# A change to a kernel

A Trainium2 kernel in raw Bass. Each change is traced through the code before it is run; then its result is given, and at the end why.

## The inputs

From the reference program:

~~~python
D_MODEL = 1024
BATCH = 1
SEQ = 256
DEPTH = 1
D_MIX = D_MODEL
HEAD_DIM = 64
D_RWKV = D_MIX // 2
D_NSA = D_MIX - D_RWKV
RWKV_HEADS = D_RWKV // HEAD_DIM
NSA_Q_HEADS = D_NSA // HEAD_DIM
NSA_KV_HEADS = 2
NSA_GROUP = NSA_Q_HEADS // NSA_KV_HEADS
D_KV = NSA_KV_HEADS * HEAD_DIM
LORA_W = 64
LORA_A = 64
LORA_G = 128
RWKV_SIZES = (D_RWKV, D_RWKV, D_RWKV, LORA_W, LORA_A, LORA_G)
N_RWKV_COLS = sum(RWKV_SIZES)
CMP_BLOCK = 32
CMP_STRIDE = 16
CMP_HIDDEN = 256
SEL_BLOCK = 64
SEL_TOPK = 16
WINDOW = 512
Q_BLOCK = 128
NSA_SIZES = (D_NSA, D_KV, D_KV, D_KV, D_KV, D_KV, D_KV, 3 * NSA_Q_HEADS)
N_NSA_COLS = sum(NSA_SIZES)
N_IN = N_RWKV_COLS + N_NSA_COLS
D_FF = -(-8 * D_MODEL // (3 * 256)) * 256
NORM_EPS = 1e-6
GN_EPS = 64e-5
NEG = -1e30
BIG = 1e30
DEPTH_2 = 2
EPS = 1e-6
BLOCK_Q = 128
D_FF_2 = 2816
GLA_HEADS = 4
GLA_DK = 64
GLA_DV = 128
GLA_GATE_RANK = 16
GLA_GATE_NORMALIZER = 16.0
GLA_CHUNK = 64
FOX_HEADS = 8
FOX_DH = 64
DSA_HEADS = 16
DSA_DH = 64
def setup_inputs(seed=0):
    out = dict(first_inputs(seed))
    for name, value in second_inputs(seed + 1).items():
        if name != "x":
            out[name + "_2"] = value
    return out
def setup_inputs(seed=0):
    import zlib
    import numpy as np
    out = dict(_drawn_inputs(seed))
    spreads = {}
    factors = {'rwkv_k_k': 2.725,
     'rwkv_lnx_w': 2.933,
     'rwkv_lnx_b': 4.095,
     'nsa_pe_k': 5.528,
     'gla_b_gate_2': 5.475,
     'gla_norm_g_2': 3.893,
     'mla_kv_norm_g_2': 8.0,
     'final_norm_g_2': 2.73}
    for name, (base, spread) in spreads.items():
        noise = np.random.default_rng([zlib.crc32(name.encode()), seed]).standard_normal(out[name].shape)
        drawn = base * np.exp(spread * noise) if base else spread * noise
        out[name] = __import__('jax').numpy.asarray(drawn.astype(out[name].dtype))
    for name, factor in factors.items():
        out[name] = (out[name] * factor).astype(out[name].dtype)
    return out
~~~

## The kernel

This version passes the check below. Parts that the changes do not touch are left out, as marked.

~~~python
from contextlib import ExitStack
import numpy as np
import concourse.bass as bass
from concourse import mybir
F32 = mybir.dt.float32
F32R = mybir.dt.float32r
U8 = mybir.dt.uint8
ALU = mybir.AluOpType
ACT = mybir.ActivationFunctionType
AX = mybir.AxisListType
P = 128
T, D = 256, 1024
# ... lines 13 to 30 left out
CONSTS = [("ident", P), ("neg_half", 2 * 16), ("gain_c", 10 * KC),
# ... lines 32 to 43 left out
IN_ITEMS = ([("col", 0), ("col", 1)] + [("col", b) for b in range(2, 6)] + [("zw", j) for j in range(4)]
            + [("za", j) for j in range(4)] + [("g", j) for j in range(4)] + [("col", b) for b in range(6, 22)]
            + [("tok", 0), ("tok", 1), ("gate", 0)])
EVEN_ITEMS = ([("small", 0)] + [("col", b) for b in range(4)] + [("gz", 0), ("gz", 1)]
              + [("tok", t, n) for n in range(3) for t in range(TT)] + [("col", b) for b in range(12, 24)])
# ... lines 49 to 59 left out
RWKV_UNITS = 16
QUADS = RWKV_UNITS // 4
LAST_LEVEL = (LEVELS - 2) * QUADS
HALF_FROM = 3 * QUADS
def build(nc, x_in, wstream, gains, consts_in, masks_in, scratch, out):
    ctx = ExitStack()
    with ctx:
        at = {}
        def sb(name, shape, dt=F32):
            at[name] = nc.sbuf_base
            return ctx.enter_context(nc.sbuf_tensor(name, shape, dt))
        def over(name, shape, under, skip=0):
            return nc.alloc_sbuf_tensor_at(name, shape, F32R, offset=at[under] + 4 * skip)
        names = ("x0_loaded x1_loaded first_loaded consts_loaded masks_loaded masks_ready gain0 gain1 land0 land1 "
                 "land2 land3 free0 free1 free2 free3 a_step v_step g_step ss_ready rstd_ready diag_ready x_done "
# ... lines 75 to 81 stand in the diff
                 "gla_k go_ready f_ps gla_ready c_ss c_rs c_n c_ps c_ev w_ps w_ev dbias_ready idx_ps idx_relu idx_acc sel_ready t5_ps t5_sb t5_out "
                 "t5_in stored").split()
        s = {n: ctx.enter_context(nc.semaphore(n)) for n in names}
        x = sb("x", [P, TT, D])
        xn = sb("xn", [P, TT, D])
        uT = sb("uT", [P, KC, T])
        yT = sb("yT", [P, KC, T])
        inh = sb("inh", [P, KC * 3 * P])
        gb = inh[:, 0:2 * D].rearrange("p (a b) -> p a b", b=D)
        sb("gate_r", [P, 2 * KC * 24])
        ring = sb("ring", [P, RING, SLOT])
        ffb = sb("ffb", [P, 4, T])
        cst = sb("cst", [P, NCONST])
        msk = sb("msk", [P, MASKS], U8)
        small = sb("small", [P, 256])
        WK = 20480
        wk = sb("wk", [P, WK])
        ps = [ctx.enter_context(nc.psum_tensor(f"ps{i}", [P, 512], F32)) for i in range(8)]
        def C(name, lo=0, hi=None):
            o, n = COL[name]
            return cst[:, o + lo:o + (n if hi is None else hi)]
        def W(off, *shape):
            n = int(np.prod(shape))
            a = wk[:, off:off + n]
            if len(shape) == 2:
                a = a.rearrange("p (a b) -> p a b", b=shape[1])
            if len(shape) == 3:
                a = a.rearrange("p (a b c) -> p a b c", b=shape[1], c=shape[2])
            return a
        ident = C("ident")
# ... lines 112 to 115 left out
        w_h = {"even": [over(f"even_h{i}", [P, KC, 3 * P], "wk", o) for i, o in enumerate((17408, 9728))],
# ... lines 117 to 158 left out
        A_PAIRS = {("tok", 0): 0, ("tok", 1): 1, ("gate", 0): 2}
# ... lines 160 to 189 left out
        def att_units(kind):
            units = []
            for t in range(TT):
                K, tk = P * (t + 1), slice(t * P, (t + 1) * P)
                if kind == "nsa":
# ... lines 195 to 206 left out
                if kind == "fox":
# ... lines 208 to 212 left out
                if kind == "dsa":
# ... lines 214 to 226 left out
        fsum_r = [over(f"fox_sum{i}", [P, T], "wk", 8704 + T * i) for i in range(2)]
        head_r = over("fox_head", [P, 8], "wk", 8448)
# ... lines 229 to 258 left out
        USED = {"in": [{"col": [it[1]], "tok": [22, 23] if it[1] else []}.get(it[0], []) for it in IN_ITEMS],
                "even": [[] for _ in EVEN_ITEMS], "odd": [[] for _ in ODD_ITEMS]}
        LOOK = {"in": 3, "even": 6, "odd": 6}
        for n, it in enumerate(EVEN_ITEMS):
            if it[0] == "col":
                USED["even"][n] = [it[1]]
            if it[0] == "tok" and it[1] == 1:
                USED["even"][n] = [[4, 5], [6, 7, 8], [9, 10, 11]][it[2]]
        for n, it in enumerate(ODD_ITEMS):
# ... lines 268 to 271 left out
        PB = {"in": 0, "even": BLOCKS["in"], "odd": BLOCKS["in"] + BLOCKS["even"]}
# ... lines 273 to 275 left out
        for k, items in (("in", IN_ITEMS), ("even", EVEN_ITEMS), ("odd", ODD_ITEMS)):
# ... lines 277 to 279 left out
        for k, items in (("in", IN_ITEMS), ("even", EVEN_ITEMS), ("odd", ODD_ITEMS)):
            for n in range(len(items)):
                late = n - {"in": len(items), "even": EVEN_ITEMS.index(("col", 12)), "odd": ODD_ITEMS.index(("q", 4))}[k]
# ... lines 283 to 295 left out
        PROJ_OF = {0: "in", 4: "even", 7: "odd"}
# ... lines 297 to 308 left out
        kind_slot = {"in": "w_in", "even": "even_in", "odd": "odd_in"}.get
        LOOPS = (FC - 6) // 4
        @block.sync
        def _(sp):
            for t in range(TT):
                sp.dma_start(x[:, t, :], x_in[t * P:(t + 1) * P, :]).then_inc(s[f"x{t}_loaded"], 16)
            cols = lambda a, lo, hi: a.rearrange("p (k f) -> p k f", k=KC)[:, :, lo:hi]
            for i in range(RING):
                if i == 0:
                    sp.dma_start(cols(ring[:, 0, :], 0, P), cols(wstream[0], 0, P)).then_inc(s["block0_loaded"], 16)
# ... lines 319 to 342 left out
        def _(pe):
            def land(i):
                pe.wait_ge(s[f"land{i % RING}"], 16 * (i // RING + 1))
            def mm(o, l, r, start=True, stop=True):
                return pe.matmul(o, l, r, start=start, stop=stop, skip_group_check=True)
            def x_T(n, t, c0, c1):
                for c in range(c0, c1):
                    last = pe.transpose(xT_at(n, t, c), x[:, t, c * P:(c + 1) * P], ident)
# ... lines 351 to 356 left out
            def warm_up():
                pe.wait_ge(s["scan_in"], 2)
# ... lines 359 to 373 left out
            def by_arrival(n, part):
                for k in range(KC):
                    pe.wait_ge(s["uT_hi"], 16 * TN[n] + 8 + k + 1)
                    for a in range(2):
                        part(k, a, 0)
                for k in range(KC):
                    pe.wait_ge(s["uT_lo"], 16 * TN[n] + 8 + k + 1)
                    last = part(k, 0, 1)
                return last
            PASSES = [(0, 0), (1, 0), (0, 1)]
            def gate_up(j, between=None):
                for m in range(2):
                    if m and between:
                        between()
# ... lines 388 to 459 left out
            def piece(o, j):
# ... lines 461 to 463 left out
                if o == 1:
                    if j == 0:
                        pe.wait_ge(s["item_ev"], IB["even"] + EVEN_ITEMS.index(("col", 11 + 1)))
                    else:
                        pe.wait_ge(s["y_lo"], Y0[o] + j)
                    for i in range(4):
                        k, t = half - c0 + i // 2, i % 2
                        last = pe.transpose(ps[bank][:, i * P:(i + 1) * P], src[:, t, k * P:(k + 1) * P], ident)
# ... lines 472 to 477 left out
                for c in range(4):
                    k = 4 * half - c0 + c
                    last = pe.transpose(ps[bank][:, c * P:(c + 1) * P], src[:, t, k * P:(k + 1) * P],
                                        C("reverse") if o == 2 else ident)
                last.then_inc(s["oT_ps"], 1)
            def out_proj(o, b):
# ... lines 484 to 486 left out
                def part(c, t, half):
# ... lines 488 to 494 left out
                if o == 0:
# ... lines 496 to 498 left out
                    for half in range(2):
                        if half:
                            pe.wait_ge(s["y_ev"], 2)
                        for c in range(2):
                            part(c, 0, half)
                    pe.wait_ge(s["wo_lo"], 3)
                    for half in range(2):
                        part(2, 0, half)
                    pe.wait_ge(s["y_lo"], 3)
                    for c in range(3):
                        part(c, 1, 0)
                        part(c, 1, 1).then_inc(s["op_chunk"], 1)
                        if c == 1:
                            rwkv_T(1)
                for c in range(3 if o == 0 else 0, KC):
# ... lines 514 to 520 left out
                    for t, half in PARTS[0:3]:
                        if o == 0 and c == 4 and t:
                            pe.wait_ge(s["y_lo"], 4)
                        last = part(c, t, half)
# ... lines 525 to 528 left out
                    if c < 5:
                        part(c, 1, 1).then_inc(s["op_chunk"], 1)
# ... lines 531 to 533 left out
                part(5, 1, 1).then_inc(s["op_chunk"], 1)
                part(6, 1, 1).then_inc(s["op_chunk"], 1)
                first_T(NORM_AFTER_OUT[o], 1)
                part(7, 1, 1).then_inc(s["op_chunk"], 1)
# ... lines 538 to 543 left out
                return ps[ITEM_BANK[q]]
            def parts(kind, blk):
                pe.wait_ge(s["lo_blk"], PB[kind] + blk + 1)
                i = (BASE[kind_slot(kind)] + blk // 3) % RING
                return w_h[kind][blk // 3 % 2], ring_r[:, i, :].rearrange("p (k f) -> p k f", k=KC)
            def col_split(kind, bank, blk, norm=None, between={}):
                w, f = parts(kind, blk), blk % 3 * P
                if norm is not None:
                    def part(k, a, b):
                        return mm(bank[:, 0:T], w[a][:, k, f:f + P], uT_r[b][:, k, :], k == 0 and not a and not b,
                                  k == KC - 1 and b == 1)
                    return by_arrival(norm, part)
                for k in range(KC):
                    if k in between:
                        between[k]()
                    for n, (a, b) in enumerate(PASSES):
# ... lines 560 to 570 stand in the diff
                return last
            def freed(n, i):
                pe.wait_ge(s["item_ps"], n)
                pe.sem_inc(s[f"free{i % RING}"], 1)
            def w_in():
                b = BASE["w_in"]
                for n, it in enumerate(IN_ITEMS):
                    q = IB["in"] + n
                    bank = item(q)
                    if it[0] == "col":
                        last = col_split("in", bank, it[1], None if n else 0)
                    elif it[0] in ("zw", "za", "g"):
                        if it == ("zw", 0):
                            pe.wait_ge(s["consts_loaded"], 16)
                            pe.wait_ge(s["lora_in"], 3)
                        src = {"zw": "w2", "za": "a2", "g": "g2"}[it[0]]
                        last = mm(bank[:, 0:T], C(src, it[1] * P, (it[1] + 1) * P), tg if it[0] == "g" else td)
                    elif it[0] == "tok":
                        last = tok_split("in", bank, 23, it[1], P, 3 * P)
# ... lines 590 to 596 left out
                    if (it[0] == "col" and it[1] % 3 == 2) or it == ("tok", 1):
                        freed(q + 1, b + 7 if it[0] == "tok" else b + it[1] // 3)
# ... lines 599 to 621 left out
            def rwkv_tok(bank, src, t):
                for c in range(4):
                    last = pe.transpose(bank[:, c * P:(c + 1) * P], src[:, c, t * P:(t + 1) * P], ident)
                last.then_inc(s["tok_ps"], 1)
            def rwkv_A(p):
                t, c, k = p // 4, p % 4, p // 2
                tk = slice(t * P, (t + 1) * P)
                if p == 0:
                    pe.wait_ge(s["ab_ready"], 1)
                    pe.wait_ge(s["tok_ev"], 2)
                    pe.wait_ge(s["bonus_read"], 1)
# ... lines 633 to 637 left out
                for h, r in enumerate(rows_):
                    mm(ps[h][:, 256:512], kT_[r, c, tk], arT[r, c, t, :]).then_inc(s["A_ps"], 1)
                if k and p % 2 == 0:
                    pe.wait_ge(s["M_ready"], k)
                for h, r in enumerate(rows_):
                    mm(ps[2 + h][:, p % 2 * P:(p % 2 + 1) * P], arT[r, c, t, 0:P], bT[r, c, tk]
                       ).then_inc(s["Mm_ps"], 1)
            def rwkv():
                pe.wait_ge(s["A_read"], RWKV_UNITS)
                i = 0
                for q in range((LEVELS - 1) * QUADS):
# ... lines 649 to 656 left out
                    if q == 0:
                        pe.wait_ge(s["tok_ev"], 4)
# ... lines 659 to 678 left out
                    if 1 <= q <= LAST_LEVEL:
                        if q >= 2:
                            pe.wait_ge(s["Mt_ready"], q - 1)
                        for j in range(4):
                            last = pe.transpose(ps[2][:, j * P:(j + 1) * P], Mm[:, 4 * ((q - 1) % QUADS) + j, :], ident)
# ... lines 684 to 732 left out
            def nsa(i):
# ... lines 734 to 752 left out
                if 2 <= i < n + 2:
                    u, a = i - 2, units[i - 2]
                    pe.wait_ge(s["p_ready"], u + 1)
                    for k in range(0, a["K"], P):
                        w = min(P, a["K"] - k)
                        last = pe.transpose(ps[5][0:w, k:k + P], nPp[:, u % 3, k:k + w], ident)
                    last.then_inc(s["pT_ps"], 1)
            def rwkv_T(t):
# ... lines 761 to 763 left out
                for c in range(4):
                    last = pe.transpose(ps[(2, 7)[t]][:, c * P:(c + 1) * P], ytok[:, t, c * P:(c + 1) * P], ident)
                last.then_inc(s["ynT_ps"], 1)
            def gla_T(t):
                pe.wait_ge(s["yn_ready"], 2 + t + 1)
                pe.wait_ge(s["item_ev"], IB["even"] + len(EVEN_ITEMS) - 2 + t)
                for c in range(4):
                    last = pe.transpose(ps[4 + t][:, c * P:(c + 1) * P], ogla[:, t, c * P:(c + 1) * P], ident)
# ... lines 772 to 793 left out
            def compress_T():
                for n in range(2):
                    for half in range(2):
                        last = pe.transpose(ps[6 + n][:, half * 48:half * 48 + 47],
                                            hrow[0:47, n, half * P:(half + 1) * P], ident[0:47, 0:47])
                last.then_inc(s["cmp_hT"], 1)
            def compress_out():
# ... lines 801 to 810 left out
                for t in range(TT):
                    last = pe.transpose(ps[7][:, t * 24:(t + 1) * 24], glT[0:24, t * P:(t + 1) * P], ident[0:24, 0:24])
                last.then_inc(s["gates_ps"], 1)
            def fox(i):
                units, b = UN["fox"], UB["fox"]
                n = len(units)
                if i < n:
                    u, a = b + i, units[i]
                    pe.wait_ge(s["item_ev"], IB["even"] + EVEN_ITEMS.index(("col", 13 + 2 * (i // 4))) + 1)
# ... lines 820 to 835 left out
                if 2 <= i < n + 2:
# ... lines 837 to 839 left out
                    for k in range(0, a["K"], P):
                        last = pe.transpose(ps[2][:, k:k + P], fPp[:, u % 3, k:k + P], ident)
                    last.then_inc(s["pT_ps"], 1)
            def dsa(i):
# ... lines 844 to 855 left out
                lag = 3 if i <= LAG_FROM else 4
                if i >= 3 and i != LAG_FROM + 1:
                    u, a = b + i - lag, units[i - lag]
                    pe.wait_ge(s[f"pT_ev{u % 2}"], (u - b) // 2 + 1)
                    if i - lag in (16, 24):
                        pe.wait_ge(s["o_ready"], u // 8 - 1)
                    for k in range(0, a["K"], P):
                        last = mm(ps[(3, 7)[u // 8 % 2]][:, u % 8 * HD:(u % 8 + 1) * HD], fPT[u % 2][:, k:k + P],
                                  a["v"][k // P], k == 0, k + P >= a["K"])
                    last.then_inc(s["o_ps"], 1)
                if 2 <= i < n + 2:
                    u, a = b + i - 2, units[i - 2]
                    pe.wait_ge(s["p_ready"], u + 1)
                    if i == LAG_FROM + 1:
                        pe.wait_ge(s["pT_ev1"], 8)
# ... lines 871 to 884 stand in the diff
                    q = IB["even"] + n
                    bank = item(q)
                    if it[0] == "small":
                        pe.wait_ge(s["small_lo"], 1)
                        def part(k, a, b_):
                            return mm(bank[0:40, 0:T], w_small[a][:, 40 * k:40 * k + 40], uT_r[b_][:, k, :],
                                      k == 0 and not a and not b_, k == KC - 1 and b_ == 1)
                        last = by_arrival(4, part)
                    elif it[0] == "gz":
                        if it[1] == 0:
                            pe.wait_ge(s["item_ev"], IB["even"] + 1)
                        last = mm(bank[:, 0:T], C("gla_gate", it[1] * P, (it[1] + 1) * P)[0:16, :], gsm[0:16, :])
                    elif it[0] == "col":
                        st = fox_steps(it)
# ... lines 899 to 906 stand in the diff
                    if it in GLA_AFTER:
                        gla(GLA_AFTER[it])
                    if st := fox_steps(it):
# ... lines 910 to 915 stand in the diff
                    c, r = h // 2, HD * (h % 2)
                    last = mm(ps[h % 2][:, c * P:(c + 1) * P], gkd[r:r + HD, c, tk], gqd[r:r + HD, c, tk])
                last.then_inc(s["A_ps"], 1)
            def gla_y(t):
                tk = slice(t * P, (t + 1) * P)
                pe.wait_ge(s["A_read"], RWKV_UNITS + t + 1)
                if t:
                    pe.wait_ge(s["s_ev"], 2)
                    pe.wait_ge(s["y_ev"], 3)
                for h in range(4):
                    o = ps[3][:, h * P:(h + 1) * P]
                    if t:
                        mm(o, gqd[:, h // 2, tk], gS[:, h // 2, (h % 2) * P:(h % 2 + 1) * P], True, False)
                    last = mm(o, gA[:, h, :], evtok[:, t, h * P:(h + 1) * P], not t, True)
                last.then_inc(s["y_ps"], 1)
            def gla(stage):
                if stage == 0:
                    pe.wait_ge(s["gla_k"], 1)
                    for c in range(2):
                        last = pe.transpose(ps[2][:, c * P:(c + 1) * P], gkd[:, c, 0:P], ident)
                    last.then_inc(s["tok_ps"], 1)
                    gla_A(0)
                if stage == 1:
                    pe.wait_ge(s["item_ev"], IB["even"] + EVEN_ITEMS.index(("col", 12)))
                    gla_y(0)
                    pe.wait_ge(s["tok_ev"], 5)
# ... lines 942 to 948 left out
            def odd_in():
# ... lines 950 to 959 left out
                for n, it in enumerate(ODD_ITEMS):
# ... lines 961 to 964 left out
                    elif it[0] == "qi":
                        blk = it[1]
                        last = col_split("odd", bank, 3 + blk)
                    elif it[0] == "q":
                        blk = 4 + it[1]
# ... lines 970 to 973 left out
                        last = col_split("odd", bank, 3 + blk, between=steps)
                    elif it[0] == "ckv":
                        last = tok_split("odd", bank, 2, it[1], P, 3 * P)
# ... lines 977 to 1000 left out
                    if it[0] in ("qi", "q") and blk % 3 == 2:
                        freed(q + 1, b + 1 + blk // 3)
                    if it == ("kh", 7) or it == ("vh", 1, 1):
                        freed(q + 1, b_ukv if it[0] == "kh" else b_ukv + 1)
                    if it == ("qi", 0):
                        pe.wait_ge(s["item_ev"], IB["odd"] + ODD_ITEMS.index(("small", 0)) + 1)
                        for t in range(TT):
                            last = pe.transpose(ps[2][:, 8 * t:8 * t + 8], wcol[0:8, t * P:(t + 1) * P], ident[0:8, 0:8])
                        last.then_inc(s["w_ps"], 1)
                    if it == ("qi", 3):
                        pe.wait_ge(s["c_n"], 1)
                        for c in range(2):
                            for t in range(TT):
                                last = pe.transpose(ps[3][:, c * T + t * P:c * T + (t + 1) * P],
                                                    ckv[:, t, c * P:(c + 1) * P], ident)
# ... lines 1016 to 1047 left out
        def _(act):
# ... lines 1049 to 1053 left out
            def squares(n):
                parts = {2: [(0, 0, D), (1, 0, D)], 3: [(0, 0, D), (1, 0, 512), (1, 512, D)],
                         4: [(t, lo, lo + 512) for t in range(TT) for lo in (0, 512)]}[SQ_PARTS[n]]
                sums = ss4 if SQ_PARTS[n] == 4 else ss3 if n == 3 else ss
                for i, (t, lo, hi) in enumerate(parts):
# ... lines 1059 to 1062 left out
                    else:
                        act.wait_ge(s["x_done"], 4 * SUM[n] + 2 * t + (1 if hi == 512 else 2))
                    A(act.activation(xn[:, 0, lo:hi], (xg2 if n == 3 else x)[:, t, lo:hi], ACT.Square, scale=D ** -0.5,
# ... lines 1066 to 1072 left out
            def norm(n):
                if n in (0, 4, 7):
# ... lines 1075 to 1079 left out
                    for blk in range(1, LOOK[PROJ_OF[n]]):
                        hi_block(PROJ_OF[n], blk)
# ... lines 1082 to 1093 left out
            def hi_block(kind, blk):
                i = BASE[kind_slot(kind)] + blk // 3
                if i == 0 and blk == 0:
                    act.wait_ge(s["block0_loaded"], 16)
                else:
                    act.wait_ge(s[f"land{i % RING}"], 16 * (i // RING + 1))
                f = blk % 3 * P
                act.copy(w_h[kind][blk // 3 % 2][:, :, f:f + P],
                         slot(i).rearrange("p (k f) -> p k f", k=KC)[:, :, f:f + P]).then_inc(s["hi_blk"], 1)
            def hi_after(kind, n):
                for blk in USED[kind][n]:
                    if blk + LOOK[kind] < BLOCKS[kind]:
                        hi_block(kind, blk + LOOK[kind])
# ... lines 1107 to 1117 left out
            def ffn(f, norm):
                q = FC * f
                def step(c, r=0, rr=0):
# ... lines 1121 to 1126 left out
                    elif f == 1 and c == FC - 2:
                        hi_block("even", 0)
# ... lines 1129 to 1154 left out
            def w_in():
                act.wait_ge(s["rest_ready"], 2)
                for n, it in enumerate(IN_ITEMS):
# ... lines 1158 to 1200 left out
                    elif name == "tok":
# ... lines 1202 to 1208 left out
                    if it == ("col", 17):
                        for t in range(TT):
                            act.wait_ge(s["tok_ps"], t + 1)
                            A(act.copy(vtok[t], ps[t][:, :]), "tok_ev")
                    if name == "col" and 14 <= j < 18:
                        if j == 14:
                            act.wait_ge(s["csm_ready"], 1)
                            act.wait_ge(s["masks_ready"], 1)
                            act.wait_ge(s["pads_ready"], 3)
                        decays(j - 14)
                A(act.activation(glT[0:24, :], glT[0:24, :], ACT.Sigmoid), "gates_ready")
            def decays(c):
                for t in range(TT):
                    tk = slice(t * P, (t + 1) * P)
                    i = 2 * c + t
                    for o, src, sc, b0 in ((E1, cs, -DECAY, 32), (E2, cs, DECAY, 40), (E3, csp, -DECAY, 32)):
                        act.activation(o[:, c, tk], src[:, c, tk], ACT.Exp, scale=sc,
                                       bias=small[:, b0 + i:b0 + i + 1]).then_inc(s["e_ready"], 1)
                if c == 3:
                    act.activation(small[:, 48:52], small[:, 52:56], ACT.Exp, scale=-DECAY).then_inc(s["e_ready"], 1)
            def rwkv():
                for n in range(2):
                    act.wait_ge(s["tok_ps"], 3 + n)
                    A(act.copy(bktok[:, n, :], ps[6 + n][:, :]), "tok_ev")
# ... lines 1233 to 1376 left out
                if 2 <= i < n + 2 and i % 2 == 0:
                    u, a = b + i - 2, units[i - 2]
                    act.wait_ge(s["pT_ps"], u + 1)
                    if i >= 4:
                        act.wait_ge(s["o_ps"], u - 1)
                    act.copy(fPT[0][:, 0:a["K"]], ps[pT_bank(i - 2)][:, 0:a["K"]]).then_inc(s["pT_ev0"], 1)
            def even_in():
                for n, it in enumerate(EVEN_ITEMS):
                    q = IB["even"] + n
                    st = fox_steps(it)
                    if st:
                        fox(st[0])
                    act.wait_ge(s["item_ps"], q + 1)
                    if it == ("col", 23):
                        piece(1, 0)
# ... lines 1392 to 1397 stand in the diff
                        A(act.activation(gz[:, it[1], :], bank, ACT.Identity, bias=C("gla_b", it[1], it[1] + 1)),
                          "item_ev")
                    elif it[0] == "col":
                        j = it[1]
                        if j < 2:
                            A(act.mul(gqT[:, j, :], bank, HD ** -0.5), "item_ev")
                        elif j < 4:
                            A(act.copy(gkT[:, j - 2, :], bank), "item_ev")
                        elif j >= 20:
                            A(act.copy(goT[:, j - 20, :], bank), "item_ev")
                        elif j % 2 == 0:
                            A(act.mul(fqT[:, (j - 12) // 2, :], bank, HD ** -0.5), "item_ev")
                        else:
                            if j == 13:
                                act.wait_ge(s["pads_ready"], 5)
# ... lines 1413 to 1416 left out
                    else:
                        _, t, w = it
                        lo, nn = (0, 256) if w == 0 else (256 + 384 * (w - 1), 384)
                        A(act.copy(evtok[:, t, lo:lo + nn], bk[:, 0:nn]), "item_ev")
                    if st:
                        fox(st[1])
                    hi_after("even", n)
                    if it == ("gz", 1):
                        log_gates()
                    if it == ("tok", 1, 1):
# ... lines 1427 to 1439 left out
            def gla_decays():
                act.wait_ge(s["gk_cs"], 1)
                for c in range(2):
                    for t in range(TT):
                        tk = slice(t * P, (t + 1) * P)
                        i = 2 * c + t
                        act.activation(gE1[:, c, tk], gcs[:, c, tk], ACT.Exp, scale=1 / 16.0,
                                       bias=small[:, 64 + i:65 + i]).then_inc(s["e_ready"], 1)
                        act.activation(gE2[:, c, tk], gcs[:, c, tk], ACT.Exp, scale=-1 / 16.0,
                                       bias=small[:, 72 + i:73 + i]).then_inc(s["e_ready"], 1)
                act.activation(small[:, 80:82], small[:, 84:86], ACT.Exp, scale=1 / 16.0).then_inc(s["e_ready"], 1)
            def gla(stage):
                if stage == 0:
                    act.wait_ge(s["tok_ps"], 5)
                    A(act.copy(gkt, ps[2][:, 0:256].rearrange("p (c n) -> p c n", c=2)), "tok_ev")
# ... lines 1455 to 1457 left out
            def odd_in():
                for n, it in enumerate(ODD_ITEMS):
# ... lines 1460 to 1478 left out
                    elif it[0] == "ki":
                        act.wait_ge(s["pads_ready"], 6)
# ... lines 1481 to 1489 left out
                    elif it[0] == "kh":
                        if j == 0:
                            act.wait_ge(s["pads_ready"], 8)
# ... lines 1493 to 1515 left out
            act.wait_ge(s["scan_in"], 2)
# ... lines 1517 to 1547 left out
        def _(gp):
            cnt = {}
            def G(ins, name="g_step"):
                cnt[name] = cnt.get(name, 0) + 1
                ins.then_inc(s[name], 1)
                gp.wait_ge(s[name], cnt[name])
            def rsqrt(o, i, scale, eps, name):
                n = i.shape[1]
                G(gp.tensor_scalar(o, i, scale, eps, ALU.mult, ALU.add))
                G(gp.tensor_tensor(o, o, C("neg_half", 0, n), ALU.pow), name)
            def norm(n):
                o = rstd(n)
                gp.wait_ge(s["ss_ready"], SQ0[n] + 1)
                if SQ_PARTS[n] == 4:
                    for t in range(TT):
                        gp.wait_ge(s["ss_ready"], SQ0[n] + 2 * t + 1)
                        G(gp.tensor_scalar(small[:, 9:10], ss4[2 * t], 1.0, 1e-6, ALU.mult, ALU.add))
                        gp.wait_ge(s["ss_ready"], SQ0[n] + 2 * t + 2)
                        G(gp.tensor_tensor(o[:, t:t + 1], ss4[2 * t + 1], small[:, 9:10], ALU.add))
                        G(gp.tensor_tensor(o[:, t:t + 1], o[:, t:t + 1], C("neg_half", 0, 1), ALU.pow), "rstd_ready")
# ... lines 1568 to 1573 left out
                else:
                    G(gp.tensor_scalar(small[:, 9:10], ss[1], 1.0, 1e-6, ALU.mult, ALU.add))
                    gp.wait_ge(s["ss_ready"], SQ0[n] + 3)
                    G(gp.tensor_tensor(o[:, 1:2], ss[2], small[:, 9:10], ALU.add))
                    G(gp.tensor_tensor(o[:, 1:2], o[:, 1:2], C("neg_half", 0, 1), ALU.pow), "rstd_ready")
            G(gp.memset(raw[:, :, 0:1], 0.0), "scan_in")
            G(gp.memset(zk[:, 2, :], 0.0), "scan_in")
            G(gp.memset(zv[:, 2, :], 0.0), "scan_in")
            gp.wait_ge(s["first_loaded"], 16)
            G(gp.tensor_scalar(mu_rest, C("mu"), -1.0, 1.0, ALU.mult, ALU.add), "rest_ready")
            G(gp.tensor_scalar(k_a_rest, C("k_a"), -1.0, 1.0, ALU.mult, ALU.add), "rest_ready")
            norm(0)
            gp.wait_ge(s["masks_loaded"], 16)
            G(gp.tensor_copy(msk[:], W(10240, MASKS)), "masks_ready")
            for k in (ksT, kwT, kcT[:]):
                G(gp.memset(k, 0.0), "pads_ready")
            G(gp.memset(Sst, 0.0))
            gp.wait_ge(s["shift_ready"], 14)
            eye = ident.unsqueeze(1).to_broadcast([P, 4, P])
            for k in range(QUADS):
                G(gp.tensor_copy(Mm[:, 4 * k:4 * k + 4, :], eye), "eye_ready")
            gp.wait_ge(s["ab_ready"], 1)
            for k in range(QUADS):
                G(gp.tensor_copy(Mt[:, 4 * k:4 * k + 4, :], eye), "eye_ready")
                if k == 3:
                    gp.wait_ge(s["item_ps"], IB["in"] + len(IN_ITEMS))
                G(gp.memset(AA4[k], 0.0), "id_ready")
            gp.wait_ge(s["bonus_read"], 1)
            for c in range(4):
                G(gp.tensor_scalar(pv[:, c, :], pv[:, c, :], C("lnx_b", c, c + 1), None, ALU.add), "pv_ready")
            for t in range(TT):
                gp.wait_ge(s["var_ready"], t + 1)
                rsqrt(small[:, 96 + 8 * t:104 + 8 * t], small[:, 112 + 8 * t:120 + 8 * t], 1.0 / HD, 64e-5, "grs_ready")
            norm(1)
            gp.wait_ge(s["gain0"], 16)
            for i, (t, half) in enumerate(PARTS):
                hs = slice(half * 512, (half + 1) * 512)
                gp.wait_ge(s["x_done"], 4 * SUM[2] + i + 1)
                G(gp.tensor_tensor(xg2[:, t, hs], x[:, t, hs], gb[:, 0, hs], ALU.mult), "xg2_ready")
            norm(2)
            G(gp.tensor_tensor(small[:, 10:12], rstd(2), rstd(2), ALU.mult))
            for t in range(TT):
                o = rstd(3)[:, t:t + 1]
                gp.wait_ge(s["ss_ready"], SQ0[3] + t + 1)
# ... lines 1618 to 1623 stand in the diff
            G(gp.memset(gS, 0.0), "id_ready")
            for t in range(TT):
                gp.wait_ge(s["var_ready"], 2 + t + 1)
                rsqrt(small[:, 128 + 4 * t:132 + 4 * t], small[:, 136 + 4 * t:140 + 4 * t], 1.0 / P, 1e-6, "grs_ready")
            norm(5)
            norm(6)
            norm(7)
            G(gp.memset(kiT, 0.0), "pads_ready")
            G(gp.memset(khT[0], 0.0), "pads_ready")
            gp.wait_ge(s["xT_ps"], 6 * TN[7] + 6)
            G(gp.memset(khT[1], 0.0), "pads_ready")
            gp.wait_ge(s["c_ss"], 2)
            rsqrt(small[:, 90:92], small[:, 88:90], 1.0 / 256, 1e-6, "c_rs")
            gp.wait_ge(s["t5_in"], 16)
            for i, a in enumerate(UN["dsa"]):
# ... lines 1639 to 1642 left out
                G(gp.tensor_tensor(dbias[:, i % 4, 0:K], a["t5"], a["sel"], ALU.add), "dbias_ready")
# ... lines 1644 to 1646 left out
        def _(v):
            cnt = {}
            def V(ins, name="v_step"):
                cnt[name] = cnt.get(name, 0) + 1
                ins.then_inc(s[name], 1)
                v.wait_ge(s[name], cnt[name])
            def spread(n, r):
                for t in range(TT):
                    v.wait_ge(s["rstd_ready"], 2 * n + t + 1)
                    V(v.tensor_scalar(diag[:, t, :], ident, r[:, t:t + 1], None, ALU.mult), "diag_ready")
# ... lines 1657 to 1687 left out
            def lo_block(kind, blk):
                i = (BASE[kind_slot(kind)] + blk // 3) % RING
                v.wait_ge(s["hi_blk"], PB[kind] + blk + 1)
                f = blk % 3 * P
                view = lambda r: r[:, i, :].rearrange("p (k f) -> p k f", k=KC)[:, :, f:f + P]
                v.tensor_tensor(view(ring_r), view(ring), w_h[kind][blk // 3 % 2][:, :, f:f + P].bitcast(F32),
# ... lines 1694 to 1717 left out
            def ffn(f, scale):
                q = FC * f
                def step(c, r=0):
# ... lines 1721 to 1739 left out
                    elif f == 1 and c == FC - 2:
                        lo_block("even", 0)
# ... lines 1742 to 1764 left out
            def w_in():
                v.wait_ge(s["scan_in"], 3)
# ... lines 1767 to 1795 left out
                V(v.tensor_tensor(small[:, 52:56], small[:, 52:56], cs[:, :, 191], ALU.add), "csm_ready")
# ... lines 1797 to 1823 left out
                v.wait_ge(s["tok_ps"], 2)
                for c in range(2):
                    V(v.tensor_tensor(pv[:, 2 * c:2 * c + 2, :], ps[2 + c][:, :].rearrange("p (a b) -> p a b", a=2),
                                      pv[:, 2 * c:2 * c + 2, :], ALU.mult), "bonus_read" if c else "v_step")
                lo_block("in", 19)
                arv = arT.rearrange("p c t (w n) -> p c t w n", w=2)
                for c in range(4):
                    v.wait_ge(s["e_ready"], 6 * c + 6)
# ... lines 1832 to 1840 left out
                v.wait_ge(s["e_ready"], 25)
                V(v.tensor_tensor(kT_, kp, E2, ALU.mult), "ab_ready")
            def rwkv():
                for u in range(RWKV_UNITS):
                    k = u // 4
                    if u % 4 == 0:
                        v.wait_ge(s["id_ready"], k + 1)
                        v.wait_ge(s["eye_ready"], QUADS + k + 1)
                    v.wait_ge(s["A_ps"], u + 1)
                    V(v.copy_predicated(Mt[:, u, :], mask(LEVELS), ps[u % 2][:, 0:P]))
                    V(v.copy_predicated(AA4[k][:, u % 4, :], msk[:, 0:512], ps[u % 2][:, :]), "A_read")
                    if u % 4 == 3:
                        v.wait_ge(s["Mm_ps"], 4 * (k + 1))
                        for par in range(2):
                            V(v.copy_predicated(Mm[:, 4 * k + par:4 * k + 4:2, :],
                                                mask(0).unsqueeze(1).to_broadcast([P, 2, P]),
# ... lines 1857 to 1859 left out
                for q in range((LEVELS - 1) * QUADS):
# ... lines 1861 to 1867 left out
                    if q < HALF_FROM:
                        V(v.copy_predicated(Mm[:, qs, :], mask(lv).unsqueeze(1).to_broadcast([P, 4, P]),
                                            ps[1][:, :].rearrange("p (u n) -> p u n", u=4)), "M_ready")
                    elif q < LAST_LEVEL:
                        new = ps[1][:, 0:256].rearrange("p (u j n) -> p u j n", u=4, n=1 << lv)
                        V(v.copy_predicated(Mm[:, qs, :].rearrange("p u (j w n) -> p u j w n", w=2, n=1 << lv)[:, :, :, 0, :],
                                            blocks(mask(lv), q)[:, :, 0, :].unsqueeze(1).to_broadcast(list(new.shape)), new),
# ... lines 1875 to 1890 left out
                for hh in range(2):
                    r = slice(hh * HD, (hh + 1) * HD)
                    V(v.tensor_tensor(Sst[r, :, hh * HD:(hh + 1) * HD],
                                      ps[2][r, :].rearrange("p (c n) -> p c n", c=4)[:, :, hh * HD:(hh + 1) * HD],
                                      small[r, 48:52].unsqueeze(2).to_broadcast([HD, 4, HD]), ALU.mult),
# ... lines 1896 to 1910 left out
            def nsa_result(g):
# ... lines 1912 to 1917 left out
                r = rden.unsqueeze(2).to_broadcast([P, 8, HD])
# ... lines 1919 to 1933 left out
            def rwkv_var(t):
# ... lines 1935 to 1939 left out
                V(v.scalar_tensor_tensor(yv, mean.unsqueeze(2).to_broadcast([P, 8, HD]), -1.0 / HD, yv,
# ... lines 1941 to 1943 left out
            def rwkv_norm(t):
                v.wait_ge(s["grs_ready"], t + 1)
                yv = ytok[:, t, :].rearrange("p (h n) -> p h n", h=8)
                V(v.tensor_tensor(yv, yv, small[:, 96 + 8 * t:104 + 8 * t].unsqueeze(2).to_broadcast([P, 8, HD]),
# ... lines 1948 to 1968 left out
            def fox_result(g):
# ... lines 1970 to 1972 left out
                V(v.tensor_tensor(ofox[:, :, 256 * g:256 * (g + 1)].rearrange("p t (h n) -> p h t n", h=4),
                                  ps[3][:, :].rearrange("p (h t n) -> p h t n", h=4, t=TT),
                                  pair(rden).to_broadcast([P, 4, TT, HD]), ALU.mult), "o_ready")
# ... lines 1976 to 1992 left out
            def dsa_result(g):
# ... lines 1994 to 1996 left out
                V(v.tensor_tensor(odsa[:, g // 2, g % 2 * 512:(g % 2 + 1) * 512].rearrange("p (h n) -> p h n", h=8),
                                  ps[(3, 7)[g % 2]][:, :].rearrange("p (h n) -> p h n", h=8),
                                  rden.unsqueeze(2).to_broadcast([P, 8, HD]), ALU.mult), "o_ready")
            def piece(o, j):
                v.wait_ge(s["y_hi"], Y0[o] + j + 1)
                if PIECES[o][j] is None:
                    ins = v.tensor_tensor(uT_r[1][:, 0:4, :], yT[:, 0:4, :], uT_r[0][:, 0:4, :].bitcast(F32),
                                          ALU.subtract)
                elif PIECES[o][j] in range(TT):
                    tk = slice(PIECES[o][j] * P, (PIECES[o][j] + 1) * P)
                    ins = v.tensor_tensor(uT_r[1][:, 0:4, tk], yT[:, 0:4, tk], uT_r[0][:, 0:4, tk].bitcast(F32),
                                          ALU.subtract)
                else:
# ... lines 2010 to 2013 left out
                    ins = v.tensor_tensor(uT_r[1][at_], ps[bank][:, :].rearrange("p (c n) -> p c n", c=n),
# ... lines 2015 to 2032 left out
                    w_lo(o, b, c)
                    if c >= 6:
                        lo_a(FFN_AFTER_OUT[o], c - 6)
                residual(1.0, NORM_AFTER_OUT[o], "op_chunk", KC * o + KC)
            def even_in():
                for blk in range(1, 10):
                    lo_block("even", blk)
                v.wait_ge(s["item_ev"], IB["even"] + EVEN_ITEMS.index(("gz", 1)) + 1)
                V(v.tensor_scalar(gmn, gz, 0.0, None, ALU.min))
                V(v.tensor_scalar(fmn[0:8, :], fz[0:8, :], 0.0, None, ALU.min))
                v.wait_ge(s["gk_ab"], 1)
                V(v.tensor_tensor(gmn, gmn, gab, ALU.subtract))
                V(v.tensor_tensor(fmn[0:8, :], fmn[0:8, :], fab[0:8, :], ALU.subtract))
                for t in range(TT):
                    V(v.tensor_tensor_scan(fsum[0:8, t * P:(t + 1) * P], C("ones")[0:8, :],
                                           fmn[0:8, t * P:(t + 1) * P],
                                           fsum[0:8, t * P - 1:t * P] if t else 0.0, ALU.mult, ALU.add),
                      "v_step")
# ... lines 2051 to 2057 stand in the diff
                        V(v.tensor_tensor_scan(gcs[:, c, tk], C("ones"), gmn[:, c, tk], 0.0, ALU.mult, ALU.add))
                mid = gcs.rearrange("p c (t n) -> p (c t) n", t=2)
                V(v.tensor_scalar(small[:, 64:68], mid[:, :, 63], -1 / 16.0, None, ALU.mult))
                V(v.tensor_scalar(small[:, 72:76], mid[:, :, 63], 1 / 16.0, None, ALU.mult))
                V(v.tensor_tensor(small[:, 84:86], gcs[:, :, 127], gcs[:, :, 63], ALU.subtract))
                V(v.tensor_tensor(small[:, 84:86], small[:, 84:86], gcs[:, :, 191], ALU.add), "gk_cs")
                for blk in range(10, 15):
                    lo_block("even", blk)
                v.wait_ge(s["f_ps"], 1)
                for c in range(4):
                    two = ps[c][:, :].rearrange("p (a b) -> p a b", a=2)
                    V(v.tensor_tensor(fbias[1][:, 2 * c:2 * c + 2, :], two,
                                      C("causal").unsqueeze(1).to_broadcast([P, 2, T]), ALU.add))
                    V(v.tensor_tensor(fbias[0][:, 2 * c:2 * c + 2, :], two[:, :, 0:P],
                                      C("causal", P, T).unsqueeze(1).to_broadcast([P, 2, P]), ALU.add))
                v.wait_ge(s["e_ready"], 25 + 9)
                V(v.tensor_tensor(gqd, gqT, gE1, ALU.mult))
                V(v.tensor_tensor(gkd, gkT, gE2, ALU.mult), "gla_k")
                for blk in range(15, 18):
                    lo_block("even", blk)
                v.wait_ge(s["id_ready"], 6)
                gla_A(0)
                lo_block("even", 18)
# ... lines 2081 to 2089 left out
                lo_block("even", 19)
                beside = {0: lambda: lo_block("even", 20), 1: lambda: lo_block("even", 21), 2: lambda: gla_var(0),
                          3: lambda: lo_block("even", 22), 4: lambda: gla_var(1), 5: lambda: lo_block("even", 23),
# ... lines 2093 to 2104 left out
            def gla_A(t):
                v.wait_ge(s["A_ps"], RWKV_UNITS + t + 1)
                if t:
                    v.wait_ge(s["y_ps"], 3)
                for par in range(2):
                    V(v.copy_predicated(gA[:, par:4:2, :], msk[:, P:2 * P].unsqueeze(1).to_broadcast([P, 2, P]),
# ... lines 2111 to 2118 left out
            def gla_norm(t):
                v.wait_ge(s["grs_ready"], 3 + t)
                yv = ogla[:, t, :].rearrange("p (h n) -> p h n", h=4)
                V(v.tensor_tensor(yv, yv, small[:, 128 + 4 * t:132 + 4 * t].unsqueeze(2).to_broadcast([P, 4, P]),
# ... lines 2123 to 2129 left out
            def odd_in():
                for blk in range(1, 7):
                    lo_block("odd", blk)
# ... lines 2133 to 2155 left out
                for blk in range(7, 13):
                    lo_block("odd", blk)
# ... lines 2158 to 2229 left out
def lay_out(i):
# ... lines 2231 to 2281 left out
    c = {
        "ident": np.eye(P), "gain_c": gain_c, "reverse": np.eye(P)[::-1], "pair_ones": np.kron(np.eye(2), np.ones((HD, HD))), "ones": np.ones((P, P)),
# ... lines 2284 to 2309 left out
def kernel(**inputs):
# ... lines 2311 to 2314 left out
    args = {n: nc.dram_tensor(n, a.shape, F32, kind="ExternalInput").ap() for n, a in arrays.items()}
    scratch = nc.dram_tensor("t5_row", (16, 384), F32, kind="Internal").ap()
    out = nc.dram_tensor("out_dram", (T, D), F32, kind="ExternalOutput").ap()
# ... lines 2318 to 2320 left out
~~~

## The check

Each version is built for the chip and then run in the instruction-level simulator with its race detector on. The run must end, and the outputs must be finite and agree with the reference within bounds. A version can fail by a data race, a semaphore race, a deadlock, NaN or inf, wrong values, a read of memory that it has not written, or a refusal by the build. The simulator fills memory that was never written with NaN and refuses most reads of bytes that still belong to an earlier tile.

## Change 1, to the kernel above

~~~diff
--- before.py
+++ after.py
@@ -75,7 +75,7 @@
                  "g23_ready xg_ready xg2_ready out0_ready out1_ready xT_ps acc_done bc_ps bc_ready gu_gate gu_ps gs_ready us_ready silu_ready h_mul h_hi h_ready down_done hi_a hi_b lo_a lo_b hi_blk lo_blk "
                  "small_hi small_lo gate_hi gate_lo uT_hi uT_lo rwkv_ready y_hi y_lo wo_hi wo_lo op_chunk "
                  "item_ps item_ev shift_ready lora_in rest_ready raw_in raw_free kk_sq a_scaled n2_ps kk_clamped kk_sqrt kk_inv inv_ps kk_scaled kk_ready rk_ready bon_ps "
-                 "bonus_read pads_ready eye_ready csm_ready e_ready scan_in block0_loaded ab_ready tok_ps tok_ev id_ready A_ps Mm_ps "
+                 "bonus_read pads_ready eye_ready csm_ready fox_clear e_ready scan_in block0_loaded ab_ready tok_ps tok_ev id_ready A_ps Mm_ps "
                  "A_read P_ps P_ev dM_ps M_ready MT_ps Mt_ready rhs_ps rhs_ev sa_ps sa_ev y_ps y_late s_ps y_ev pv_ready s_ev var_ready "
                  "grs_ready yn_ready ynT_ps ynT_ev cmp_z cmp_h cmp_row cmp_hT cmp_hact cmp_kv cmp_ready "
                  "gates_ready gates_ps gate_tok S_ps max_ready p_ready pT_ps npT_ev pT_ev0 pT_ev1 o_ps o_ready oT_ps gk_ab gk_cs "
@@ -560,11 +560,9 @@
                         last = mm(bank[:, 0:T], w[a][:, k, f:f + P], uT_r[b][:, k, :],
                                   k == 0 and n == 0, k == KC - 1 and n == 2)
                 return last
-            def tok_split(kind, bank, blk, t, lo, hi, between=None):
+            def tok_split(kind, bank, blk, t, lo, hi):
                 w = parts(kind, blk)
                 for k in range(KC):
-                    if between:
-                        between(k)
                     for n, (a, b) in enumerate(PASSES):
                         last = mm(bank[:, 0:hi - lo], uT_r[b][:, k, t * P:(t + 1) * P], w[a][:, k, lo:hi],
                                   k == 0 and n == 0, k == KC - 1 and n == 2)
@@ -871,14 +869,6 @@
                     for k in range(0, a["K"], P):
                         last = pe.transpose(ps[pT_bank(i - 2)][:, k:k + P], fPp[:, u % 3, k:k + P], ident)
                     last.then_inc(s["pT_ps"], 1)
-            def fox_sums(h):
-                if h == 0:
-                    pe.wait_ge(s["gk_cs"], 1)
-                for part in range(2):
-                    last = mm(ps[h // 2][:, h % 2 * T:(h % 2 + 1) * T], head_r[0:8, h:h + 1].to_broadcast([8, P]),
-                              fsum_r[part][0:8, :], part == 0, part == 1)
-                if h == 7:
-                    last.then_inc(s["f_ps"], 1)
             def even_in():
                 b = BASE["even_in"]
                 for n, it in enumerate(EVEN_ITEMS):
@@ -899,8 +889,7 @@
                         last = col_split("even", bank, it[1], between={KC // 2: lambda: fox(st[0])} if st else {})
                     else:
                         _, t, w = it
-                        last = tok_split("even", bank, 5 + 3 * w, t, 0 if w else P, 3 * P,
-                                         fox_sums if it == ("tok", 0, 2) else None)
+                        last = tok_split("even", bank, 5 + 3 * w, t, 0 if w else P, 3 * P)
                     last.then_inc(s["item_ps"], 1)
                     if (it[0] == "col" and it[1] % 3 == 2) or (it[0] == "tok" and it[1] == 1):
                         freed(q + 1, b + 1 + it[2] if it[0] == "tok" else b + it[1] // 3)
@@ -910,6 +899,14 @@
                         fox(st[1])
                     if it == ("col", 21):
                         piece(1, 0)
+                    if it == ("tok", 1, 1):
+                        pe.wait_ge(s["gk_cs"], 1)
+                        for h in range(8):
+                            for part in range(2):
+                                last = mm(ps[h // 2][:, h % 2 * T:(h % 2 + 1) * T],
+                                          head_r[:, h:h + 1].to_broadcast([P, P]), fsum_r[part][:, :],
+                                          part == 0, part == 1)
+                        last.then_inc(s["f_ps"], 1)
             def gla_A(t):
                 tk = slice(t * P, (t + 1) * P)
                 for h in range(4):
@@ -1392,6 +1389,7 @@
                     bk = ps[ITEM_BANK[q]]
                     bank = bk[:, 0:T]
                     if it[0] == "small":
+                        act.wait_ge(s["fox_clear"], 1)
                         A(act.copy(gsm[0:16, :], bk[0:16, 0:T]))
                         A(act.activation(fz[0:8, :], bk[32:40, 0:T], ACT.Identity, bias=C("fox_b")[0:8, :]), "item_ev")
                     elif it[0] == "gz":
@@ -1618,6 +1616,7 @@
                 G(gp.tensor_tensor(o, ss3[t], small[:, 10 + t:11 + t], ALU.mult))
                 rsqrt(o, o, 1.0, 1e-6, "rstd_ready")
             norm(4)
+            G(gp.memset(W(8448, 3 * T), 0.0), "fox_clear")
             for k in fkT:
                 G(gp.memset(k, 0.0), "pads_ready")
             G(gp.memset(gA, 0.0), "id_ready")
@@ -2051,7 +2050,7 @@
                 V(v.tensor_scalar(fsum_r[0][0:8, :], fsum[0:8, :], -1.0, None, ALU.mult))
                 V(v.scalar_tensor_tensor(fsum_r[1][0:8, :], fsum[0:8, :], -1.0, fsum_r[0][0:8, :].bitcast(F32),
                                          ALU.mult, ALU.subtract))
-                V(v.tensor_copy(head_r[0:8, :], ident[0:8, 0:8]))
+                V(v.tensor_copy(head_r[:, :], ident[:, 0:8]))
                 for c in range(2):
                     for t in range(TT):
                         tk = slice(t * P, (t + 1) * P)
~~~

### Trace

1. The hunks, in order.
- Names: adds semaphore `fox_clear`.
- `tok_split`: loses the `between` argument and its call.
- `fox_sums(h)` is removed. It held the wait on `gk_cs` 1, sixteen matmuls with K=8 into `ps[0..3]`, and the `f_ps` increment.
- PE `even_in`: the `tok_split` call no longer passes `fox_sums`.
- PE `even_in`: after item `("tok", 1, 1)`, a wait on `gk_cs` 1, sixteen matmuls with K=128 from `head_r[:, h:h + 1]` and `fsum_r[part][:, :]` into `ps[h // 2]`, then `f_ps`.
- ACT `even_in`: item `small` waits on `fox_clear` 1.
- GpSimd: `memset(W(8448, 3 * T), 0.0)` after `norm(4)`, incrementing `fox_clear`.
- VectorE: the `head_r` copy grows from `[0:8, :]` to all 128 partitions of `ident[:, 0:8]`.

2. Item order. `EVEN_ITEMS` runs: n=0 small; n=1..4 col 0..3; n=5, 6 gz; n=7 `("tok",0,0)`, 8 `("tok",1,0)`, 9 `("tok",0,1)`, 10 `("tok",1,1)`, 11 `("tok",0,2)`, 12 `("tok",1,2)`; n=13.. col 12..23. The sums ran inside item 11, one head per k. They now run in one block just after item 10 and before item 11. The removed block's single wait, `gk_cs` 1, returns in the new block, and `f_ps` still gets one increment. The `in` and `odd` calls of `tok_split` that are printed pass six arguments, which fits the new signature.

3. Can the earlier `gk_cs` wait close a cycle? VectorE reaches `gk_cs` after `lo_block("even", 1..9)`, `item_ev` for n=6, and `gk_ab` 1. The lo blocks need `hi_blk` up to block 9. With `LOOK["even"]` = 6, `norm(4)` issues blocks 1..5 and `hi_after` for col 0..3 issues 6..9, all by n=4. `log_gates()` follows n=6 on ACT; its body is left out. None of this needs PE past item 6.
Before the change PE met the wait in item 11 at k=0, after `parts("even", 11)` waited `lo_blk` for block 11, which VectorE issues only after `gk_cs`. Item 9 uses block 5+3·1 = 8, and so does item 10; block 8 comes before `gk_cs`. The new wait is therefore a real wait, and it can be met.

4. PSUM banks. For h=0: `ps[0][:, 0:256]`; h=1: `ps[0][:, 256:512]`; h=4: `ps[2][:, 0:256]`; h=7: `ps[3][:, 256:512]`. The two groups in one bank run one after the other: h=0 ends at part 1 before h=1 starts, so the second start clears only bits and leaves finished data in place. The reader waits `v.wait_ge(s["f_ps"], 1)` as before.
Does an item near n=10 still sit in `ps[0..3]` while ACT evacuates it? The old code wrote `ps[0]` at k=0 of item 11, after `item(q)`, whose waits are left out along with `ITEM_BANK`. The printed lines name no item bank among 0..3, so nothing here shows a conflict.

5. Bytes of the memset. `W(8448, 768)` covers elements 8448..9215 of `wk`. `head_r` lies at 8448..8455, `fsum_r[0]` at 8704..8959 and `fsum_r[1]` at 8960..9215. The range ends exactly at the end of `fsum_r[1]` and stays below `w_h["even"][1]` at 9728, so the early `hi_block("even", ...)` copies are not hit.

6. Memset against the VectorE writes. `G` increments `fox_clear` on the memset itself. ACT waits on it before item 0 and increments `item_ev` later. VectorE waits `item_ev` for n=6 before it writes `fsum_r[...][0:8, :]` and `head_r`. `gk_cs` follows those writes through `V`'s self-waits, and PE waits on `gk_cs`. The chain memset → ACT → VectorE → PE is closed by semaphores on engine instructions. GpSimd `norm(4)` waits only on `ss_ready`, which ACT raises before `even_in`, so the wait on `fox_clear` cannot block for ever. With one increment and one wait at 1, no semaphore race arises.

7. Memset against earlier users of 8448..9215. It follows `norm(4)`, whose `ss_ready` counts come after ACT's squares, which wait on `x_done` for the residual of the second FFN. The `fkT`, `gA` and `gS` memsets stand at the same place. The layout of the other `wk` views is left out. The printed lines show no live user in this range.

8. The values, if the bytes are read as laid down. `head_r[p, h]` is 1 for p=h and 0 otherwise, rows 8..127 included. Rows 8..127 of `fsum_r` hold 0.0 from the memset. The product over 128 rows adds 0·0 to the old sum, so the numbers do not change. K=128, M=128 through a step-0 broadcast, and N=256 fit the array and one bank.

9. Who writes the newly read bytes, and under which name? `over` creates separate tensors with `nc.alloc_sbuf_tensor_at(name, shape, F32R, offset=...)`.
- `fox_head`: all 128 rows are now written under its own name by `tensor_copy(head_r[:, :], ident[:, 0:8])`. Closed by that line.
- `fox_sum0`, `fox_sum1`: the only printed writes under these names are `fsum_r[0][0:8, :]` and `fsum_r[1][0:8, :]`. Rows 8..127 are last written by the memset through `W`, that is under the name `wk`, as F32.
The first new matmul, h=0, part 0, reads `fsum_r[0][:, :]`, 128 partitions under the name `fox_sum0`. Partitions 8..127 of those bytes belong to `wk`. The check refuses most reads of bytes that still belong to another tile. The old read stopped at row 8, the limit of what VectorE wrote. The printed code follows the same pattern elsewhere: `ring_r` is rewritten by `lo_block` under its own name before PE reads it, and `uT_r[0]` is read back as `uT_r[0].bitcast(F32)` rather than through the underlying tensor. This read happens on every schedule.

10. A second question about the same bytes: they reach a float32r matmul operand from an F32 memset. The Trainium skill, in "DMA: Bandwidth & Descriptors", says only that a float32r destination counts as a cast for a DMA. On whether the build rejects an F32 producer for a float32r matmul input, the Trainium skill does not say. A refusal would come before any run, but it rests on builder behaviour that is not printed, and the memset names a different tensor from the one the matmul reads.

11. Weighing. Ordering, semaphores and arithmetic hold on the printed lines. The fault that is certain on every schedule is the read of `fsum_r[0]` rows 8..127, bytes last written as `wk` and never as `fox_sum0`. A build refusal over float32r and a bank conflict in the unseen item banks are possible only. The forecast is a refused read of another tile's bytes at the first of the new matmuls.

Verdict before the run: it reads memory that it has not written, or goes out of bounds (chance of passing: 27 in 100).

### Result

The version read memory that it had not written, or went out of bounds.

~~~text
RuntimeError: Attempt to read data for sbuf tensor fox_sum0_70 (id: 45) accessed memory that's potentially conflicting with
  - wk (line 70, 
~~~

## Trying a fix

Step 9 found it: the message's `fox_sum0` read meets bytes belonging to `wk`, matching rows 8..127 of `fsum_r[0]`. `fox_sum1` has the same slip. Each needs all 128 rows written under its own name before rows 0..7, on VectorE, whose F32R writes are already in use.

~~~diff
--- before.py
+++ after.py
@@ -2048,4 +2048,6 @@
                                            fsum[0:8, t * P - 1:t * P] if t else 0.0, ALU.mult, ALU.add),
                       "v_step")
+                for i in range(2):
+                    V(v.tensor_copy(fsum_r[i][:, :], W(8704 + T * i, T)))
                 V(v.tensor_scalar(fsum_r[0][0:8, :], fsum[0:8, :], -1.0, None, ALU.mult))
                 V(v.scalar_tensor_tensor(fsum_r[1][0:8, :], fsum[0:8, :], -1.0, fsum_r[0][0:8, :].bitcast(F32),
~~~

The copies read the zeros as `wk` and write them as `fox_sum0` and `fox_sum1`, at the same offsets; the two printed writes then fill rows 0..7. `V` orders all of it before `gk_cs`, and no waited count changes. The risks are a left-out layout that puts `fsum` or another live view in 8704..9215, and a bank conflict with items near the moved sums. Offsets 8448, 8704 and 8960 suggest that `fsum` likely lies outside, so a pass is more likely than not. Chance of passing: 73 in 100.

The patched version passed the check.

The run confirms that full writes under `fox_sum0` and `fox_sum1` satisfy the check (not run on a chip). The copies put the zeros of rows 8..127 back where they were, and the two printed writes then fill rows 0..7, so the program computes the same and only the check falls quiet, for two extra VectorE instructions. "no waited count changes" is false: `V` counts both on `v_step`, so its later self-waits rise by two. The forecast guessed at the left-out place of `fsum`.

## Why change 1 failed

The rule comes from the check's statement and the message: most reads are refused while the bytes belong to another tile, this matmul's among them, and a clear through the underlying tensor does not pass them to the overlay. Before the change `fsum_r[part][0:8, :]` kept the read within VectorE's rows. On a chip these rows would, on the printed lines, hold the memset's zeros, ordered by `fox_clear`, `item_ev` and `gk_cs`.

The trace in hindsight. One count in step 6 is false: `fox_clear` has two waits at 1, not one, because `G` makes GpSimd wait on the semaphore it has just incremented; the conclusion of that step does not change. Its claim that GpSimd's `norm(4)` waits only on `ss_ready` is also false: `G` makes it wait on its own increments of `g_step` and `rstd_ready`, which cannot block for ever, and part of `norm` is left out. Step 9 decided the case by listing the writers under each name. The offsets of step 5 recount correctly: 8448+768 = 9216 = 8960+256.

Steps 3, 4 and 7 rested on left-out lines (`log_gates`, `ITEM_BANK`, the `wk` layout). The run reached the simulator, so the build refusal raised in step 10 did not occur. The patched version keeps the block after `("tok", 1, 1)` and the `wk` memset, and it passed, which settles for the simulator the cycle doubt of step 3, the bank doubt of step 4 and the doubt of step 7 about live users of the cleared range.

To carry over. When a read of a tensor placed with `alloc_sbuf_tensor_at` over another tensor is widened, check that every newly read byte was last written under the overlay's own name. A clear through the underlying tensor leaves those bytes owned by it.
